# A change to a kernel

A Trainium2 kernel in Tile. Each change is traced through the code before it is run; then its result is given, and at the end why.

## The inputs

From the reference program:

~~~python
D_MODEL = 1024
BATCH = 1
SEQ = 512
DEPTH = 2
GRID_W = 64
CTX_LEN = 256
N_MIXERS = 2
BLK = 128
WINDOW = 128
ROPE_BASE = 10000.0
EPS = 1e-6
NEG_INF = -1e30
A_HEADS = 16
A_KV_HEADS = 4
A_GROUP = A_HEADS // A_KV_HEADS
A_HEAD_DIM = 64
A_WIDTH = A_HEADS * A_HEAD_DIM
A_KV_WIDTH = A_KV_HEADS * A_HEAD_DIM
A_IN = A_WIDTH + 2 * A_KV_WIDTH + A_WIDTH
B_HEADS = 16
B_NOPE = 64
B_ROPE = 32
B_V = 64
B_Q_RANK = 256
B_KV_RANK = 128
B_WIDTH = B_HEADS * B_V
B_IN = B_Q_RANK + B_KV_RANK + B_ROPE + B_WIDTH
DEPTH_2 = 1
NA_W = D_MODEL // 2
NA_HEAD_DIM = 64
NA_HEADS = NA_W // NA_HEAD_DIM
NA_KH = 8
NA_KW = 16
ML_W = D_MODEL // 2
ML_HEADS = 4
ML_HEAD_DIM = ML_W // ML_HEADS
MIX_W = NA_W + ML_W
ML_CHUNK = 64
CONV_W = 5
IN_SPLITS = (NA_W,) * 4 + (ML_W,) * 5 + (ML_HEADS,) * 4
IN_W = 4 * NA_W + 5 * ML_W + 4 * ML_HEADS
_drawn_inputs = setup_inputs
def setup_inputs(seed=0):
    out = dict(first_inputs(seed))
    for name, value in second_inputs(seed + 1).items():
        if name != "x":
            out[name + "_2"] = value
    return out
def setup_inputs(seed=0):
    import zlib
    import numpy as np
    out = dict(_drawn_inputs(seed))
    spreads = {}
    factors = {'norm_g_0': 8.0,
     'ada_b_0': 3.476,
     'a_sinks_0': 8.0,
     'norm_g_1': 8.0,
     'ada_b_1': 4.908,
     'b_q_norm_1': 8.0,
     'b_kv_norm_1': 8.0,
     'final_g': 2.801,
     'b_ada_2': 4.155,
     'norm_w_2': 2.695,
     'conv_b_2': 58.921,
     'rpb_2': 8.0,
     'ml_norm_w_2': 3.666}
    for name, (base, spread) in spreads.items():
        noise = np.random.default_rng([zlib.crc32(name.encode()), seed]).standard_normal(out[name].shape)
        drawn = base * np.exp(spread * noise) if base else spread * noise
        out[name] = __import__('jax').numpy.asarray(drawn.astype(out[name].dtype))
    for name, factor in factors.items():
        out[name] = (out[name] * factor).astype(out[name].dtype)
    return out
~~~

## The kernel

This version passes the check below. Parts that the changes do not touch are left out, as marked.

~~~python
from collections import deque
from contextlib import ExitStack
from itertools import chain
import numpy as np
import concourse.bass as bass
import concourse.tile as tile
from concourse import mybir
from concourse._compat import with_exitstack
F32 = mybir.dt.float32
F32R = mybir.dt.float32r
I32 = mybir.dt.int32
AF = mybir.ActivationFunctionType
ALU = mybir.AluOpType
AX = mybir.AxisListType
PSUM = bass.MemoryType.PSUM
DRAM = bass.MemoryType.DRAM
P = 128
D = 1024
T = 512
C = 256
TC = T + C
KT = D // P
EPS = 1e-6
NEG = -1e30
MAGIC = float(0x5F3759DF)
URGENT = 300
V_G0, V_B0, V_G1, V_B1, V_G2, V_B2, V_C, V_CC, V_C2 = 0, 8, 32, 40, 64, 72, 96, 104, 112
NV1 = 120
U_BIN, U_CB, U_CW, U_ML, U_QN, U_KN = 0, 36, 44, 84, 88, 90
NV2 = 91
# ... lines 31 to 38 stand in the diff
    ps = ctx.enter_context(tc.tile_pool(name="ps", bufs=2, space=PSUM))
    dr = ctx.enter_context(tc.tile_pool(name="dr", bufs=1, space=DRAM))
    phases = []
    def open_phase(name, keep=0):
        close_phase(keep)
        st = ExitStack()
        phases.append((st, st.enter_context(tc.tile_pool(name=name, bufs=2))))
    def close_phase(keep=0):
        while len(phases) > keep:
            phases.pop()[0].close()
    n_ = [0]
    def t_(shape, dt, tag, bufs=None, pool=sb):
        n_[0] += 1
        return pool.tile(list(shape), dt, tag=tag, name=f"{tag}_{n_[0]}", bufs=bufs)
    def w_(shape, dt, tag, bufs=None, level=-1):
        return t_(shape, dt, tag, bufs, phases[level][1])
    def spt():
        return t_([P, 1024], F32, "s", 2, ps)
    def tpt(shape=(P, 512)):
        return t_(shape, F32, "t", 2, ps)
    def opt(shape=(P, 512)):
        return t_(shape, F32, "o", 1, ps)
    wide = [2, 0]
    def acc(shape=(P, 512)):
# ... lines 63 to 67 left out
        return opt(shape) if turn == "o" else t_(shape, F32, "acc", 1, ps)
    def dram(shape, name):
        return dr.tile(list(shape), F32, tag=name, name=name)
    ident = t_([P, P], F32, "ident", 1, cp)
    nc.sync.dma_start(out=ident, in_=A["ident"])
# ... lines 73 to 75 left out
    for src, dst, n in (("vec1", v1, NV1), ("vec2", v2, NV2)):
        st = w_([n, P], F32, "vst", 2)
        nc.scalar.dma_start(out=st, in_=A[src])
        pt = tpt((P, P))
        PE.transpose(out=pt[:, 0:n], in_=st, identity=ident[0:n, 0:n])
        V.tensor_copy(out=dst, in_=pt[:, 0:n])
    sel = t_([P, 2 + 2 * P], F32, "sel", 1, cp)
    nc.scalar.dma_start(out=sel, in_=A["sel"])
    sinkb = t_([P, 16], F32, "sinkb", 1, cp)
    nc.scalar.dma_start(out=sinkb, in_=A["sinks"].partition_broadcast(P))
    nsink = t_([P, 16], F32, "nsink", 1, cp)
    sc = w_([P, 24], F32, "sc", 1)
    S.activation(out=sc, in_=v1[:, V_C:V_C + 24], func=AF.Tanh, scale=0.5)
    V.scalar_tensor_tensor(out=sc, in0=sc, scalar=1.0, in1=v1[:, V_C:V_C + 24], op0=ALU.add, op1=ALU.mult)
# ... lines 90 to 92 left out
        V.tensor_scalar(out=cst[:, :, :, r],
                        in0=sc[:, 8 * r:8 * r + 8].unsqueeze(2).to_broadcast([P, KT, 16]),
                        scalar1=0.5, scalar2=None, op0=ALU.mult)
    V.tensor_scalar(out=cst2, in0=sc[:, 16:24].unsqueeze(2).to_broadcast([P, KT, 32]),
                    scalar1=0.5, scalar2=None, op0=ALU.mult)
# ... lines 98 to 109 left out
        V.tensor_scalar(out=i, in0=v.bitcast(I32), scalar1=1, scalar2=None, op0=ALU.arith_shift_right)
        nv = t_([P, n], F32, f"nw_n{n}", 2)
        V.tensor_scalar(out=nv, in0=v, scalar1=-0.5, scalar2=None, op0=ALU.mult)
        j = t_([P, n], I32, f"nw_j{n}", 2)
        V.tensor_scalar(out=j, in0=i, scalar1=-1.0, scalar2=MAGIC, op0=ALU.mult, op1=ALU.add)
# ... lines 115 to 132 left out
        V.tensor_scalar(out=v, in0=sq[:, 0:1], scalar1=sq[:, 1:2], scalar2=EPS, op0=ALU.add, op1=ALU.add)
    def soon(n=URGENT):
        return tc.high_priority(offset=n)
    def copy(e, out, in_):
        if e is S:
            S.copy(out=out, in_=in_)
        else:
            e.tensor_copy(out=out, in_=in_)
    def split_into(hi, lo, src, he=V, le=G):
        copy(he, hi, src)
        le.tensor_tensor(out=lo, in0=src, in1=fv(hi), op=ALU.subtract)
# ... lines 144 to 156 left out
    def wsplit(src, shape):
        hi = t_(shape, F32R, "wh", 4)
        lo = t_(shape, F32R, "wl", 4)
        split_into(hi, lo, src, w_hi[0], G)
# ... lines 161 to 168 left out
    def mm3(o, pairs, first=True, last=True):
        n = len(pairs)
        for i, ((ah, al), (bh, bl)) in enumerate(pairs):
            PE.matmul(out=o, lhsT=ah, rhs=bh, start=(first and i == 0), stop=False)
            PE.matmul(out=o, lhsT=ah, rhs=bl, start=False, stop=False)
            PE.matmul(out=o, lhsT=al, rhs=bh, start=False, stop=(last and i == n - 1))
    class HT:
        def __init__(self, with_ctx):
            self.lat = t_([P, 2, KT, T], F32R, "hT", 1)
            self.ctx = t_([P, 2, KT, C], F32R, "hTc", 1) if with_ctx else None
        def block(self, part, k0, n, b):
            if b < 4:
                return self.lat[:, part, k0:k0 + n, b * P:(b + 1) * P]
            return self.ctx[:, part, k0:k0 + n, (b - 4) * P:(b - 3) * P]
        def toks(self, k, t0, n):
            if t0 < T:
                return tuple(self.lat[:, i, k, t0:t0 + n] for i in range(2))
            return tuple(self.ctx[:, i, k, t0 - T:t0 - T + n] for i in range(2))
# ... lines 187 to 232 left out
    class Ada:
# ... lines 234 to 237 left out
        def rows(self, raw):
            n = raw[0].shape[2]
            o = acc((P, n))
            for r in range(2):
                for j in range(4):
                    PE.matmul(out=o[32 * j:32 * j + 32, :], lhsT=self.stat[:, 4 * r + j], rhs=raw[r][:, j, :],
                              start=(r == 0), stop=(r == 1), tile_position=(0, 32 * j))
            R = t_([P, 512], F32, "adaR", 1)
            S.copy(out=R[:, 0:n], in_=o)
            return R
        def cols(self, raw, c0):
# ... lines 249 to 251 left out
            for s in range(n):
                PE.matmul(out=pc[:, 2 * s:2 * s + 2], lhsT=R[:, s * P:(s + 1) * P], rhs=sel[:, 0:2],
                          start=True, stop=True)
            k0 = c0 // P
            b0 = self.bcol + k0
            V.tensor_tensor(out=self.mod[:, k0:k0 + n, :], in0=pc.rearrange("p (s r) -> p s r", s=n),
                            in1=v1[:, b0:b0 + n].unsqueeze(2).to_broadcast([P, n, 2]), op=ALU.add)
# ... lines 259 to 263 left out
        def job_cols(self, n):
            raw = raw_w(self.w[:, n * 256:(n + 1) * 256])
            yield 0
            self.cols(raw, n * 256)
            yield 1.5
# ... lines 269 to 272 left out
        def job_gates(self, n):
            raw = raw_w(self.w[:, 2048 + n * 256:2304 + n * 256])
            yield 0
            R = self.rows(raw)
            for r, gt in enumerate(self.gates):
                pg = acc((P, 256))
                PE.matmul(out=pg, lhsT=sel[:, 2 + r * P:2 + (r + 1) * P], rhs=R[:, 0:256], start=True, stop=True)
                g = gt[:, n * 256:n * 256 + 256]
                V.tensor_tensor(out=g, in0=g, in1=pg, op=ALU.add)
            yield 1.5
    def norm_T(x, rs, ht, b, ada, r):
        for half in range(2):
# ... lines 285 to 287 left out
            pt = tpt()
            for q in range(4):
                PE.transpose(out=pt[:, q * P:(q + 1) * P], in_=xs[:, q * P:(q + 1) * P], identity=ident)
            for q in range(4):
                k = half * 4 + q
                gc, bc = ada.gs[:, k, r:r + 1], ada.mod[:, k, r:r + 1]
                if half:
                    S.activation(out=hf[:, q, :], in_=pt[:, q * P:(q + 1) * P], func=AF.Identity, scale=gc, bias=bc)
                else:
                    V.tensor_scalar(out=hf[:, q, :], in0=pt[:, q * P:(q + 1) * P], scalar1=gc, scalar2=bc,
                                    op0=ALU.mult, op1=ALU.add)
            split_into(ht.block(0, 4 * half, 4, b), ht.block(1, 4 * half, 4, b), hf, *((V, G) if half else (S, V)))
# ... lines 300 to 313 left out
        V.stream_shuffle(out=sh[r0:r1], in_=x, mask=mask)
        G.tensor_tensor(out=sh[r0:r1], in0=sh[r0:r1], in1=tab[r0:r1, 1], op=ALU.mult)
        V.tensor_tensor(out=x, in0=x, in1=tab[r0:r1, 0], op=ALU.mult)
        V.tensor_tensor(out=x, in0=x, in1=sh[r0:r1], op=ALU.add)
# ... lines 318 to 320 left out
    def job_gate_T(store, w_ap, ht, segs, bias=None):
        w = split_T(raw_c(w_ap))
        yield 0
        sg = w_([P, sum(n for _, n in segs)], F32, "sg", 2)
        for t0, n in segs:
# ... lines 326 to 338 left out
            yield n / 98.0
        store["sg"] = sg
    def transpose_split(dst_h, dst_l, tt, n):
        S.copy(out=dst_h[:, 0:n], in_=tt[:, 0:n])
        V.tensor_tensor(out=dst_l[:, 0:n], in0=tt[:, 0:n], in1=fv(dst_h[:, 0:n]), op=ALU.subtract)
    def halves(dst, o_lo, o_hi):
        S.mul(out=dst, in_=o_hi, mul=0.5)
        V.scalar_tensor_tensor(out=dst, in0=o_lo, scalar=0.5, in1=dst, op0=ALU.mult, op1=ALU.add)
    def job_wo(store, w_ap):
        raw = [raw_k(w_ap, k) for k in range(2)]
        store["w"] = [[wsplit(r[:, h * 512:h * 512 + 512], [P, 512]) for h in range(2)] for r in raw]
        yield 0
# ... lines 351 to 354 left out
    def out_proj(w_ap, w, O, nb, gate_of, x_src, done, post, early):
        w = list(w)
        for k in range(2, KT):
# ... lines 358 to 360 left out
            split_into(hi, lo, r, S, G if k % 3 == 2 else V)
# ... lines 362 to 365 left out
        def finish(b, o, xt):
            sq = t_([P, 2], F32, "sqf", 4)
            for h in range(2):
# ... lines 369 to 371 left out
                V.tensor_tensor(out=xt[:, cs], in0=xt[:, cs], in1=y, op=ALU.add)
                S.activation(out=y, in_=xt[:, cs], func=AF.Square, scale=float(D ** -0.5), accum_out=sq[:, h:h + 1])
            v = t_([P, 2], F32, "vf", 4)
            V.tensor_scalar(out=v[:, 0:1], in0=sq[:, 0:1], scalar1=sq[:, 1:2], scalar2=EPS, op0=ALU.add, op1=ALU.add)
            done(b, xt, v)
        def products(group):
            big = [(b, spt(), t_([P, D], F32, "wr", 3)) for b in group]
            for b, o, xt in big:
                nc.scalar.dma_start(out=xt, in_=x_src(b))
            for k in range(KT):
                for b, o, xt in big:
# ... lines 383 to 386 left out
        for b in range(nb):
            finish(*cur.pop(0))
            if not cur and b + 1 < nb:
# ... lines 390 to 392 left out
        post(nb - 1)
    ada0 = Ada(0, A["ada_w_0"], A["ada_b_0"], cst1, V_B0, V_G0)
    ada1 = Ada(1, A["ada_w_1"], A["ada_b_1"], cst1, V_B1, V_G1)
    ada2 = Ada(2, A["w_ada_2"], A["b_ada_2"], cst2, V_B2, V_G2)
    o0_d = dram((2, D, TC), "o0_d")
    o1_d = dram((2, D, T), "o1_d")
    o2_d = dram((2, D, T), "o2_d")
    def put_o(o_dram, O, c, t0, src):
        n = src.shape[1]
        if O is not None:
            split_into(*O.toks(c, t0, n), src, S, G)
            return
        os = w_([P, 2, n], F32R, "os", 1)
        split_into(os[:, 0], os[:, 1], src, S, G)
        nc.sync.dma_start(out=o_dram[:, c * P:(c + 1) * P, t0:t0 + n].rearrange("a p t -> p a t"), in_=fv(os))
    def get_o(o_dram, O, c):
        for t, t0, n in ((O.lat, 0, T), (O.ctx, T, C)):
# ... lines 410 to 415 left out
    w0 = A["a_w_in_0"]
    KK, VV = {}, []
# ... lines 418 to 423 left out
    def job_k0(c, halved=False):
        w = split_T(raw_c(w0[:, 1024 + c * P:1024 + (c + 1) * P]))
        yield 0
        st = None
        if halved:
            st = half_T(w)
            yield 0
        kf = w_([P, TC], F32, "qf", 2)
        for t0, n in SEGS:
            o = proj_T(w, ht, t0, n, st)
            with soon():
                S.copy(out=kf[:, t0:t0 + n], in_=o)
            yield n / 98.0
        do_rope(kf[:, 0:T], rope0, M16, 0, P)
        for e in range(2):
            kk = w_([P, 2, TC], F32R, "kk", 3)
            a, z = 64 * e, 64 - 64 * e
            split_into(kk[a:a + 64, 0, :], kk[a:a + 64, 1, :], kf[a:a + 64])
            nc.sync.dma_start(out=fv(kk[z:z + 64]), in_=fv(kk[a:a + 64]))
            KK[2 * c + e] = kk
    def job_q0(c, halved=False):
        w = split_T(raw_c(w0[:, P * c:P * c + P]))
        yield 0
        st = None
        if halved:
            st = half_T(w)
            yield 0
        qf = w_([P, TC], F32, "qf", 2)
        for t0, n in SEGS:
            o = proj_T(w, ht, t0, n, st)
            with soon():
                S.mul(out=qf[:, t0:t0 + n], in_=o, mul=0.125)
            yield n / 98.0
        do_rope(qf[:, 0:T], rope0, M16, 0, P)
        q = w_([P, 2, TC], F32R, "q", 2)
        for e in range(2):
            a, z = 64 * e, 64 - 64 * e
            split_into(q[a:a + 64, e, :], q[z:z + 64, e, :], qf[a:a + 64], S, V)
        un0[c]["q"] = q
    X = []
    for b in range(6):
        xt = w_([P, D], F32, "x", 6)
        nc.sync.dma_start(out=xt, in_=A["x"][b * P:(b + 1) * P] if b < 4 else A["ctx"][(b - 4) * P:(b - 3) * P])
        X.append(xt)
# ... lines 468 to 479 left out
    xT = w_([P, KT, TC], F32, "xT", 1)
    for b, xt in enumerate(X):
        v = t_([P, 1], F32, "v1", 2)
        meansq(xt, v)
        V.tensor_scalar(out=xt, in0=xt, scalar1=rsqrt(v, 1), scalar2=None, op0=ALU.mult)
        for half in range(2):
            pt = tpt()
            for q in range(4):
                k = half * 4 + q
                PE.transpose(out=pt[:, q * P:(q + 1) * P], in_=xt[:, k * P:(k + 1) * P], identity=ident)
            copy(S if half else V, xT[:, 4 * half:4 * half + 4, b * P:(b + 1) * P],
                 pt.rearrange("p (k t) -> p k t", k=4))
    wide[0] = 1
    ht = HT(True)
    for half in range(2):
        for c0 in (512 * half, 1024 + 512 * half):
            ada0.cols(raws[c0], c0)
        for k in range(4 * half, 4 * half + 4):
            for (t0, n), r in zip(SEGS, range(2)):
                x_ = xT[:, k, t0:t0 + n]
                gc, bc = ada0.gs[:, k, r:r + 1], ada0.mod[:, k, r:r + 1]
                if r:
                    S.activation(out=x_, in_=x_, func=AF.Identity, scale=gc, bias=bc)
                else:
                    V.tensor_scalar(out=x_, in0=x_, scalar1=gc, scalar2=bc, op0=ALU.mult, op1=ALU.add)
                hi, lo = ht.toks(k, t0, n)
                split_into(hi, lo, x_, S, G if (k + r) % 2 else V)
# ... lines 507 to 512 left out
    nc.scalar.dma_start(out=rope0, in_=A["ropeA"])
    mask0 = w_([P, 896], F32, "mask", 1)
    nc.scalar.dma_start(out=mask0, in_=A["maskA"])
# ... lines 516 to 521 left out
    def job_v0():
        wv = split_N(raw_w(w0[:, 1280:1536]))
        yield 0
        for b in range(6):
            o = proj_N(wv, ht, b, 256).rearrange("p (h d) -> p h d", h=4)
            vv = w_([P, 4, 2, 64], F32R, "v", 6)
            split_into(vv[:, :, 0, :], vv[:, :, 1, :], o, S, V)
            VV.append(vv)
            yield 2.6
    def attend0(c):
        kv = c // 2
        q, kk = un0[c]["q"], KK[kv]
        for bp in range(3):
            op = opt((P, 512)).rearrange("p (b e q) -> p b e q", b=2, e=2)
            for bi in range(2):
                b = 2 * bp + bi
                q0 = b * P
                lo_b, hi_b = (max(b - 1, 0), min(b + 1, 3)) if b < 4 else (0, -1)
                nl = (hi_b - lo_b + 1) * P
                if b == 3:
                    segs, c0, m0 = [(256, T, C), (512, lo_b * P, nl)], 256, 0
                    keyb = [4, 5] + list(range(lo_b, hi_b + 1))
                else:
                    segs, c0 = ([(512 - nl, lo_b * P, nl)] if nl else []) + [(512, T, C)], 512 - nl
                    m0 = {0: 3 * P, 1: 2 * P, 2: 2 * P}.get(b, 0)
                    keyb = list(range(lo_b, hi_b + 1)) + [4, 5]
                nk = len(keyb) * P
                nm = t_([P, 2], F32, "nm", 4)
                dn = t_([P, 2], F32, "dn", 4)
                es = t_([P, 2], F32, "es", 4)
                pp = []
                for e in range(2):
                    s_ = spt()
                    for (sc0, k0, n) in segs:
                        for part in range(2):
                            PE.matmul(out=s_[:, sc0:sc0 + n], lhsT=q[:, e, q0:q0 + P], rhs=kk[:, part, k0:k0 + n],
                                      start=(part == 0), stop=(part == 1))
                    pt = w_([P, 640], F32, "p", 6)
                    h = 2 * c + e
                    V.tensor_tensor_reduce(out=pt[:, 0:nk], in0=s_[:, c0:c0 + nk], in1=mask0[:, m0:m0 + nk],
                                           scale=-1.0, scalar=nsink[:, h:h + 1], op0=ALU.add, op1=ALU.min,
                                           accum_out=nm[:, e:e + 1])
                    S.activation(out=pt[:, 0:nk], in_=pt[:, 0:nk], func=AF.Exp, scale=-1.0,
                                 bias=nm[:, e:e + 1], accum_out=dn[:, e:e + 1])
                    pp.append(pt)
                V.tensor_tensor(out=es, in0=nm, in1=sinkb[:, 2 * c:2 * c + 2], op=ALU.add)
                S.activation(out=es, in_=es, func=AF.Exp)
                V.tensor_tensor(out=dn, in0=dn, in1=es, op=ALU.add)
                V.reciprocal(out=dn, in_=dn)
                for e in range(2):
                    normalise(pp[e][:, 0:nk], dn[:, e:e + 1], nk, G if e else V)
                oo = op[:, bi].rearrange("p e q -> p (e q)")
                for k2 in range(0, len(keyb), 2):
                    kbs = keyb[k2:k2 + 2]
                    tt = tpt()
                    for kj in range(len(kbs)):
                        for e in range(2):
                            PE.transpose(out=tt[:, (2 * kj + e) * P:(2 * kj + e + 1) * P],
                                         in_=pp[e][:, (k2 + kj) * P:(k2 + kj + 1) * P], identity=ident)
                    ph = w_([P, 512], F32R, "pth", 4)
                    pl = w_([P, 512], F32R, "ptl", 4)
                    transpose_split(ph, pl, tt, 256 * len(kbs))
                    for kj, kb in enumerate(kbs):
                        vt = VV[kb][:, kv].rearrange("p a d -> p (a d)")
                        for x_, part in enumerate((ph, pl)):
                            PE.matmul(out=oo, lhsT=vt, rhs=part[:, kj * 256:kj * 256 + 256],
                                      start=(k2 + kj == 0 and x_ == 0), stop=(k2 + kj == len(keyb) - 1 and x_ == 1))
                yield 3.2 if b < 4 else 1.4
            og = w_([P, 2, P], F32, "og", 6)
            for e in range(2):
                a, z = 64 * e, 64 - 64 * e
                halves(og[a:a + 64], op[a:a + 64, :, e, :], op[z:z + 64, :, e, :])
            pending.append((c, bp, og.rearrange("p b q -> p (b q)")))
# ... lines 595 to 600 left out
    def gate0(c):
        while pending and pending[0][0] <= c:
            c_, bp, og = pending.popleft()
            G.tensor_tensor(out=og, in0=og, in1=un0[c_]["sg"][:, bp * 256:bp * 256 + 256], op=ALU.mult)
            put_o(o0_d, O, c_, bp * 256, og)
            if c < 7:
                break
    def normalise(p_, r, n, e):
        if e is G:
            G.tensor_tensor(out=p_, in0=p_, in1=r.to_broadcast([P, n]), op=ALU.mult)
        elif e is S:
            S.mul(out=p_, in_=p_, mul=r)
        else:
            V.tensor_scalar(out=p_, in0=p_, scalar1=r, scalar2=None, op0=ALU.mult)
    def resume(job):
        yield 0
        yield from job
# ... lines 618 to 623 left out
    for c in range(8):
# ... lines 625 to 629 left out
        if c == 7:
            fill.add("wo", 0, job_wo(wo, A["a_w_o_0"]))
# ... lines 632 to 637 left out
        weave(attend0(c), 15.6, fill, ("u", c) if c < 7 else None)
    wide[0] = 1
    open_phase("lr")
    w1 = A["b_w_in_1"]
    cqT = [w_([P, 2, T], F32R, f"cq{i}", 1) for i in range(2)]
    ckvT = [w_([P, TC], F32R, f"ckv{i}", 1) for i in range(2)]
    krf = w_([P, TC], F32, "krf", 1)
    open_phase("wo0", 1)
    def wide_w(c0, cols):
        n = sum(cols)
        hl = [[w_([P, 4, n], F32R, t, 2) for t in ("wah", "wal")] for _ in range(2)]
        at = 0
        for m in cols:
            raw = raw_w(c0[:, at:at + m])
            for h in range(2):
                split_into(hl[h][0][:, :, at:at + m], hl[h][1][:, :, at:at + m], raw[h], S, G)
            at += m
        return lambda k, a=0: (hl[k // 4][0][:, k % 4, a:], hl[k // 4][1][:, k % 4, a:])
    wa = []
    def x_src0(b):
        return A["x"][b * P:(b + 1) * P] if b < 4 else A["ctx"][(b - 4) * P:(b - 3) * P]
# ... lines 659 to 664 stand in the diff
        V.scalar_tensor_tensor(out=lo, in0=src, scalar=col, in1=fv(hi), op0=ALU.mult, op1=ALU.subtract)
    def ranks(b):
        a0 = 0 if b < 4 else 256
        n = 416 - a0
        kv = 256 - a0
        o = acc((P, n))
        mm3(o, [(O.toks(k, b * P, P), wa[0](k, a0)) for k in range(KT)])
        sq = t_([P, 2], F32, "sqr", 4)
        xn = w_([P, 416], F32, "xn", 1)
        if b < 4:
            S.activation(out=xn[:, 0:256], in_=o[:, 0:256], func=AF.Square, scale=1 / 16.0, accum_out=sq[:, 1:2])
        S.activation(out=xn[:, kv:kv + P], in_=o[:, kv:kv + P], func=AF.Square, scale=float(P ** -0.5),
                     accum_out=sq[:, 0:1])
        m = 2 if b < 4 else 1
        V.tensor_scalar(out=sq[:, 0:m], in0=sq[:, 0:m], scalar1=EPS, scalar2=None, op0=ALU.add)
        rs = rsqrt(sq[:, 0:m], m)
        if b < 4:
            V.tensor_scalar(out=xn[:, 0:256], in0=o[:, 0:256], scalar1=rs[:, 1:2], scalar2=None, op0=ALU.mult)
        V.tensor_scalar(out=xn[:, kv:kv + P], in0=o[:, kv:kv + P], scalar1=rs[:, 0:1], scalar2=None, op0=ALU.mult)
        S.copy(out=xn[:, kv + P:n], in_=o[:, kv + P:n])
        pt = tpt()
        for k in range(kv // P + 1):
            PE.transpose(out=pt[:, k * P:(k + 1) * P], in_=xn[:, k * P:(k + 1) * P], identity=ident)
        PE.transpose(out=pt[0:32, 384:512], in_=xn[:, kv + P:n], identity=ident)
        ts = slice(b * P, (b + 1) * P)
        for k in range(kv // P):
            scale_split(cqT[0][:, k, ts], cqT[1][:, k, ts], pt[:, k * P:(k + 1) * P], qng[:, k:k + 1])
        scale_split(ckvT[0][:, ts], ckvT[1][:, ts], pt[:, kv:kv + P], v2[:, U_KN:U_KN + 1])
        S.copy(out=krf[64:96, ts], in_=pt[0:32, 384:512])
    out_proj(A["a_w_o_0"], wo["w"], O, 6, lambda b: ada0.gates[0 if b < 4 else 1], x_src0, done0, ranks,
# ... lines 695 to 699 left out
    nc.scalar.dma_start(out=rope1, in_=A["ropeB"])
    do_rope(krf[64:96, 0:T], rope1, M8, 64, 96)
    KT1 = [w_([96, 2, TC], F32R, "kt", 4) for _ in range(4)]
    split_into(KT1[0][64:96, 0, :], KT1[0][64:96, 1, :], krf[64:96])
    for i in (1, 2, 3):
        nc.sync.dma_start(out=fv(KT1[i][64:96]), in_=fv(KT1[0][64:96]))
    Q1 = t_([P, 4, 2, T], F32R, "hTc", 1)
    grp = {}
    un1 = [{} for _ in range(8)]
    def job_group1(g):
        rq = t_([P, 2, 384], F32, "wr", 3)
        nc.sync.dma_start(out=rq, in_=A["b_w_uq_1"][:, 384 * g:384 * g + 384].rearrange("(k p) f -> p k f", p=P))
        rk = t_([P, 512], F32, "wr", 3)
        nc.sync.dma_start(out=rk, in_=A["b_w_ukv_1"][:, 512 * g:512 * g + 512])
        yield 0
        rq4 = rq.rearrange("p k (h x) -> p k h x", x=96)
        wq = [w_([P, 2, 256], F32R, t, 1) for t in ("wqh", "wql")]
        split_into(wq[0].rearrange("p k (h x) -> p k h x", x=64), wq[1].rearrange("p k (h x) -> p k h x", x=64),
                   rq4[:, :, :, 0:64])
        wr_ = [t_([P, 2, P], F32R, t, 4) for t in ("wh", "wl")]
        split_into(wr_[0].rearrange("p k (h x) -> p k h x", x=32), wr_[1].rearrange("p k (h x) -> p k h x", x=32),
                   rq4[:, :, :, 64:96])
        wk = [w_([P, 2, 4, 64], F32R, t, 1) for t in ("wkh", "wkl")]
        split_into(wk[0], wk[1], rk.rearrange("p (h t x) -> p t h x", t=2, x=64))
# ... lines 724 to 730 stand in the diff
        split_into(qr[0], qr[1], qrf)
        grp[g] = (wq, wkf, qr)
        yield 1.3
    def job_pair1(c):
        yield 0
        g, p2 = divmod(c, 2)
        wq, wkf, qr = grp[g]
        cs = slice(p2 * P, (p2 + 1) * P)
        ks, qs = [], []
        for e in range(2):
            ks.append(KT1[(2 * c + e) % 4])
            q = Q1[0:96, (2 * c + e) % 4]
            for i in range(2):
                hq = 2 * p2 + e
                nc.sync.dma_start(out=fv(q[64:96, i, :]), in_=fv(qr[i][32 * hq:32 * hq + 32]))
            qs.append(q)
        for t0, n in SEGS:
            o = acc((P, n))
            mm3(o, [((wkf[0][:, 0, cs], wkf[1][:, 0, cs]), (ckvT[0][:, t0:t0 + n], ckvT[1][:, t0:t0 + n]))])
            for e in range(2):
                split_into(ks[e][0:64, 0, t0:t0 + n], ks[e][0:64, 1, t0:t0 + n], o[64 * e:64 * e + 64], S, V)
            yield 1.0
        o = acc()
        mm3(o, [((wq[0][:, k, cs], wq[1][:, k, cs]), (cqT[0][:, k], cqT[1][:, k])) for k in range(2)])
# ... lines 755 to 779 stand in the diff
                    for k0, n in SEGS:
# ... lines 781 to 818 stand in the diff
        fill.add(("pair", c), 4.5, job_pair1(c))
    add_pair(0)
    for c in range(8):
        if c < 7:
            add_pair(c + 1)
        fill.add(("u", c), 5.2, job_gate_T(un1[c], w1[:, 416 + P * c:544 + P * c], ht, SEGS[:1]))
        if c == 7:
            fill.add("wo", 0, job_wo(wo, A["b_w_o_1"]))
        fill.add("a", 1.5, ada2.job_cols(c))
        if 3 <= c < 7:
            fill.add("g", 1.5, ada1.job_gates(c - 3))
    wide[0] = 2
    fill.until(("pair", 0))
    wide[0] = 0
    w_hi[0] = S
    O = None
    for c in range(8):
        weave(attend1(c), 18.0, fill, ("u", c) if c < 7 else None)
    w_hi[0] = V
    wide[0] = 1
    open_phase("wo1")
    w2 = A["w_in_2"]
    bcol = lambda c: v2[:, U_BIN + c:U_BIN + c + 1]
    vnat_d = dram((T, D), "vnat_d")
    fg = w_([P, D], F32, "fg", 1)
    nc.scalar.dma_start(out=fg, in_=A["final_g"].partition_broadcast(P))
    bv = w_([P, 512], F32, "bv", 1)
    nc.scalar.dma_start(out=bv, in_=A["b_in"][1024:1536].partition_broadcast(P))
    wv = []
    def done1(b, xt, v):
        V.tensor_tensor(out=xt, in0=xt, in1=fg, op=ALU.mult)
        vz = t_([P, 1], F32, "vz", 2)
        meansq(xt, vz)
        V.tensor_scalar(out=vz, in0=vz, scalar1=EPS, scalar2=None, op0=ALU.subtract)
        V.scalar_tensor_tensor(out=v[:, 1:2], in0=v[:, 0:1], scalar=EPS, in1=vz, op0=ALU.mult, op1=ALU.add)
        r = rsqrt(v, 2)
        norm_T(xt, r[:, 1:2], O, b, ada2, 0)
        for h in range(2):
# ... lines 857 to 862 stand in the diff
        vf = w_([P, 512], F32, "y", 6)
        V.tensor_tensor(out=vf, in0=o, in1=bv, op=ALU.add)
        vh = w_([P, 8, 2, 64], F32R, "vh", 1)
        split_into(vh[:, :, 0, :], vh[:, :, 1, :], vf.rearrange("p (h d) -> p h d", h=8), S, V)
        nc.sync.dma_start(out=vnat_d[b * P:(b + 1) * P, :], in_=fv(vh).rearrange("p h a d -> p (h a d)"))
    out_proj(A["b_w_o_1"], wo["w"], O, 4, lambda b: ada1.gates[0], lambda b: x1_d[b * P:(b + 1) * P, :], done1,
             na_values, lambda: wv.append(wide_w(w2[:, 1024:1536], (256, 256))))
    ht = O
    open_phase("ml1")
    open_phase("na", 1)
    ada2.open_gates(1)
    negm_d = dram((8, T), "negm_d")
    gcol = t_([P, 4, 64], F32, "gcol", 1, cp)
    fcol = t_([P, 4, 64], F32, "fcol", 1, cp)
    def job_rows():
        rg_ = w_([P, KT, 16], F32, "rgate", 1)
        nc.sync.dma_start(out=rg_, in_=w2[:, 4608:4624].rearrange("(k p) f -> p k f", p=P))
        wgh = []
        for i in range(2):
            hl = [t_([P, 4, P], F32R, t, 4) for t in ("wh", "wl")]
            wz = w_([P, 4, P], F32, "qf", 2)
# ... lines 884 to 886 left out
            split_into(hl[0], hl[1], wz)
            wgh.append(hl)
        gb = t_([P, 1], F32, "gb", 1, cp)
        nc.scalar.dma_start(out=gb, in_=A["b_gate"])
        yield 0
        o = proj_T(lambda k: (wgh[k // 4][0][:, k % 4], wgh[k // 4][1][:, k % 4]), ht, 0, T)
        pre = w_([P, T], F32, "ptl", 2)
        S.activation(out=pre, in_=o, func=AF.Identity, bias=gb)
        fg_ = w_([64, T], F32, "pth", 2)
        S.copy(out=fg_, in_=pre[64:128])
        la = w_([64, T], F32, "ptl", 2)
        V.scalar_tensor_tensor(out=la, in0=fg_, scalar=-1.0, in1=fg_, op0=ALU.mult, op1=ALU.max)
        S.activation(out=la, in_=la, func=AF.Exp, scale=-1.0)
        S.activation(out=la, in_=la, func=AF.Ln, bias=1.0)
        V.scalar_tensor_tensor(out=fg_, in0=fg_, scalar=0.0, in1=la, op0=ALU.min, op1=ALU.subtract)
        ones = w_([64, T], F32, "qf", 2)
        G.memset(ones, 1.0)
        Bt = w_([64, T], F32, "pth", 2)
# ... lines 905 to 909 left out
        V.tensor_tensor(out=gt_, in0=pre[0:64], in1=Bt, op=ALU.subtract)
# ... lines 911 to 913 left out
        V.tensor_tensor(out=Bt, in0=Bt, in1=Mt, op=ALU.add)
        S.activation(out=Bt, in_=Bt, func=AF.Exp, scale=-1.0)
        V.tensor_scalar(out=Mt, in0=Mt, scalar1=-1.0, scalar2=None, op0=ALU.mult)
        for i in range(2):
            nc.sync.dma_start(out=negm_d[4 * i:4 * i + 4, :], in_=Mt[32 * i:32 * i + 4, :])
        for src, dst in ((gt_, gcol), (Bt, fcol)):
            pt = tpt((P, 4 * 64))
            for b in range(4):
                PE.transpose(out=pt[:, 64 * b:64 * b + 64], in_=src[:, b * P:(b + 1) * P], identity=ident[0:64, 0:64])
            V.tensor_copy(out=dst, in_=pt.rearrange("p (b r) -> p b r", b=4))
        yield 5.2
    nmask = w_([P, 80], F32, "nmask", 1)
    nc.scalar.dma_start(out=nmask, in_=A["maskN"])
    WIN = [(0, 24), (8, 32), (24, 32), (40, 24)]
    un2 = [{} for _ in range(4)]
    VW = t_([P, 2, 8, 2, P], F32, "hTc", 1)
    def job_nq(c):
        w = split_T(raw_c(w2[:, P * c:P * c + P]))
        yield 0
        o = proj_T(w, ht, 0, T)
        qf = w_([P, T], F32, "qf", 2)
        S.activation(out=qf.rearrange("p (j r c) -> p r j c", j=4, r=8),
                     in_=o.rearrange("p (r j c) -> p r j c", r=8, j=4), func=AF.Identity, scale=0.125,
                     bias=qb8[:, c:c + 1])
        q = w_([P, 2, T], F32R, "q", 2)
        for e in range(2):
            a, z = 64 * e, 64 - 64 * e
            split_into(q[a:a + 64, e, :], q[z:z + 64, e, :], qf[a:a + 64], S, V)
        un2[c]["q"] = q
        yield 5.2
    def job_nk(c):
        w = split_T(raw_c(w2[:, 512 + P * c:640 + P * c]))
        yield 0
        o = proj_T(w, ht, 0, T)
        kf = w_([P, T], F32, "qf", 2)
        S.activation(out=kf, in_=o, func=AF.Identity, bias=bcol(4 + c))
        kks = []
        for e in range(2):
            kk = w_([P, 2, T], F32R, "kk", 3)
            a, z = 64 * e, 64 - 64 * e
            split_into(kk[a:a + 64, 0, :], kk[a:a + 64, 1, :], kf[a:a + 64])
            nc.sync.dma_start(out=fv(kk[z:z + 64]), in_=fv(kk[a:a + 64]))
            kks.append(kk)
        yield 5.2
        un2[c]["k"] = kks
    def attend2(c):
        braw = w_([P, 2, 8, 32], F32, "braw", 1)
        for r in range(8):
            nc.scalar.dma_start(out=braw[16 * r:16 * r + 16], in_=A["rpb"][:, 2 * c:2 * c + 2, 7 - r:15 - r, :])
        bm = [w_([P, 2, 8, n], F32, f"bm{n}_{i}", 1) for i, n in enumerate((24, 32, 24))]
        for i, (w0_, n, m0) in enumerate(((8, 24, 0), (0, 32, 24), (0, 24, 56))):
            for e in range(2):
                G.tensor_tensor(out=bm[i][:, e], in0=braw[:, e, :, w0_:w0_ + n],
                                in1=nmask[:, m0:m0 + n].unsqueeze(1).to_broadcast([P, 8, n]), op=ALU.add)
        vw = []
        for j, (c0, wd) in enumerate(WIN):
            for hh in range(2):
                vt = VW[:, c % 2, 2 * j + hh]
                src = vnat_d.rearrange("(r c) f -> r c f", c=64)[4 * hh:4 * hh + 4, c0:c0 + wd,
                                                                  256 * c:256 * c + 256]
                nc.sync.dma_start(out=vt[0:4 * wd].rearrange("p e d -> p (e d)"), in_=src)
                vw.append(vt)
        q, kks = un2[c]["q"], un2[c]["k"]
        og = w_([P, T], F32, "og", 1)
        og4 = og.rearrange("p (r j c) -> p j r c", r=8, j=4)
        for jp in range(2):
            op = opt().rearrange("p (j e q) -> p j e q", j=2, e=2)
            for ji in range(2):
                j = 2 * jp + ji
                c0, wd = WIN[j]
                nk = 8 * wd
                s_ = spt()
                nm = t_([P, 2], F32, "nm", 4)
                dn = t_([P, 2], F32, "dn", 4)
                pt = w_([P, 2, 256], F32, "p", 2)
                bmj = bm[{0: 0, 3: 2}.get(j, 1)]
                for e in range(2):
                    so = s_[:, 512 * e:512 * e + nk]
                    for part in range(2):
                        PE.matmul(out=so, lhsT=q[:, e, j * P:(j + 1) * P],
                                  rhs=kks[e][:, part].rearrange("p (r c) -> p r c", c=64)[:, :, c0:c0 + wd],
                                  start=(part == 0), stop=(part == 1))
                    V.tensor_tensor_reduce(out=pt[:, e, 0:nk], in0=so, in1=bmj[:, e].rearrange("p r w -> p (r w)"),
                                           scale=-1.0, scalar=3e38, op0=ALU.add, op1=ALU.min,
                                           accum_out=nm[:, e:e + 1])
                    S.activation(out=pt[:, e, 0:nk], in_=pt[:, e, 0:nk], func=AF.Exp, scale=-1.0,
                                 bias=nm[:, e:e + 1], accum_out=dn[:, e:e + 1])
                V.reciprocal(out=dn, in_=dn)
                G.tensor_tensor(out=pt[:, :, 0:nk], in0=pt[:, :, 0:nk],
                                in1=dn.unsqueeze(2).to_broadcast([P, 2, nk]), op=ALU.mult)
                tt = tpt()
                kc = 4 * wd
                for e in range(2):
                    for hh in range(2):
                        PE.transpose(out=tt[0:kc, (2 * hh + e) * P:(2 * hh + e + 1) * P],
                                     in_=pt[:, e, hh * kc:(hh + 1) * kc], identity=ident)
                ph = w_([P, 512], F32R, "pth", 2)
                pl = w_([P, 512], F32R, "ptl", 2)
                transpose_split(ph[0:kc], pl[0:kc], tt[0:kc], 512)
                for e in range(2):
                    for hh in range(2):
                        for x_, part in enumerate((ph, pl)):
                            cs = slice((2 * hh + e) * P, (2 * hh + e + 1) * P)
                            PE.matmul(out=op[:, ji, e], lhsT=vw[2 * j + hh][0:kc, e].bitcast(F32R),
                                      rhs=part[0:kc, cs], start=(hh == 0 and x_ == 0), stop=(hh == 1 and x_ == 1))
                yield 1.8
            for e in range(2):
                a, z = 64 * e, 64 - 64 * e
                dst = og4[a:a + 64, 2 * jp:2 * jp + 2]
                src = [op[s:s + 64, :, e, :].rearrange("p j (r c) -> p j r c", r=8) for s in (a, z)]
                for ji in range(2):
                    halves(dst[:, ji], src[0][:, ji], src[1][:, ji])
# ... lines 1026 to 1031 stand in the diff
        c0 = 2048 + 512 * i + P * h
        w = split_T(raw_c(w2[:, c0:c0 + P]))
        yield 0
        o = proj_T(w, ht, 0, T)
        up = w_([P, T + 4], F32, "up", 1)
        G.memset(up[:, 0:2], 0.0)
        G.memset(up[:, T + 2:T + 4], 0.0)
        S.activation(out=up[:, 2:T + 2], in_=o, func=AF.Identity, bias=bcol(16 + f))
        cv = w_([P, T], F32, "cv", 1)
        cw = lambda j: v2[:, U_CW + 8 * j + f:U_CW + 8 * j + f + 1]
        V.tensor_scalar(out=cv, in0=up[:, 0:T], scalar1=cw(0), scalar2=v2[:, U_CB + f:U_CB + f + 1],
                        op0=ALU.mult, op1=ALU.add)
        for j in range(1, 5):
            V.scalar_tensor_tensor(out=cv, in0=up[:, j:j + T], scalar=cw(j), in1=cv, op0=ALU.mult, op1=ALU.add)
        th = w_([P, T], F32, "zb", 1)
        S.activation(out=th, in_=cv, func=AF.Tanh, scale=0.5)
        V.scalar_tensor_tensor(out=cv, in0=th, scalar=1.0, in1=cv, op0=ALU.add, op1=ALU.mult)
        hi = w_([P, T], F32R, f"mq{i}h", 2, 0)
        lo = w_([P, T], F32R, f"mq{i}l", 2, 0)
        sc_ = 0.5 if i == 0 else 0.5 * P ** -0.5
        S.mul(out=hi, in_=cv, mul=sc_)
        V.scalar_tensor_tensor(out=lo, in0=cv, scalar=sc_, in1=fv(hi), op0=ALU.mult, op1=ALU.subtract)
        MQ[i][h] = (hi, lo)
        yield 5.2
    bmoz = [w_([P, 512], F32, "bmoz", 2, 0) for _ in range(2)]
    for i in range(2):
        nc.scalar.dma_start(out=bmoz[i], in_=A["b_in"][3072 + 512 * i:3584 + 512 * i].partition_broadcast(P))
    one2 = t_([P, 4, 2], F32, "one2", 1, cp)
    G.memset(one2, 1.0)
    def job_mv(half):
        w = split_N(raw_w(w2[:, 3072 + 256 * half:3328 + 256 * half]))
        yield 0
        for b in range(4):
# ... lines 1065 to 1068 left out
            split_into(d[:, :, 0:P], d[:, :, P:2 * P], vf.rearrange("p (h d) -> p h d", h=2), S, V)
            if half == 0:
                V.tensor_copy(out=MV[b][:, :, 256:258], in_=one2)
            yield 2.6
# ... lines 1073 to 1076 left out
    def job_o(half):
        w = split_N(raw_w(w2[:, 3584 + 256 * half:3840 + 256 * half]))
        yield 0
        for b in range(4):
# ... lines 1081 to 1086 left out
            yield 2.6
# ... lines 1088 to 1109 left out
    def scores2(h):
# ... lines 1111 to 1118 left out
        for i in range(4):
# ... lines 1120 to 1132 left out
            ph = w_([P, 640], F32R, "mph", 5)
            pl = w_([P, 640], F32R, "mpl", 5)
            split_into(ph, pl, wt, S, G)
            PM.append((ph, pl))
            yield 0.9
        PM2[h] = PM
    def head2(h):
# ... lines 1140 to 1145 left out
        for b in range(4):
            for d in range(2):
                o = opt((P, 258))
                srcs = range(0, b + 1) if d == 0 else range(b, 4)
                for n, i in enumerate(srcs):
                    c0 = (b - i) * P if d == 0 else (T - i * P) + b * P
                    for x_ in range(2):
                        PE.matmul(out=o, lhsT=PM[i][x_][:, c0:c0 + P], rhs=MV[i][:, h],
                                  start=(n == 0 and x_ == 0), stop=(n == len(srcs) - 1 and x_ == 1))
                dn = t_([P, 1], F32, "mdn", 4)
                V.tensor_tensor(out=dn, in0=o[:, 256:257], in1=fcol[:, b, 32 * d + h:32 * d + h + 1], op=ALU.max)
                V.scalar_tensor_tensor(out=dn, in0=o[:, 256:257], scalar=-1.0, in1=dn, op0=ALU.mult, op1=ALU.max)
                V.reciprocal(out=dn, in_=dn)
                hx = w_([P, P], F32, "hx", 4)
                S.mul(out=hx, in_=o[:, 0:P], mul=dn)
                V.scalar_tensor_tensor(out=hx, in0=o[:, P:2 * P], scalar=dn, in1=hx, op0=ALU.mult, op1=ALU.add)
                if d == 0:
                    h0 = hx
            hd = hd4[:, b]
            G.tensor_tensor(out=hd, in0=h0, in1=hx, op=ALU.add)
            G.tensor_tensor(out=hd, in0=hd, in1=SO[b][:, fs], op=ALU.mult)
            bs = t_([P, 6], F32, "bst", 4)
            V.bn_stats(out=bs, in_=hd)
            V.bn_aggr(out=ba[:, b], in_=bs)
            yield 1.0
        v4 = t_([P, 4], F32, "v4", 2)
        V.tensor_scalar(out=v4, in0=ba[:, :, 1], scalar1=EPS, scalar2=None, op0=ALU.add)
        rs = rsqrt(v4, 4)
        for b in range(4):
            V.tensor_scalar(out=hd4[:, b], in0=hd4[:, b], scalar1=ba[:, b, 0:1], scalar2=rs[:, b:b + 1],
                            op0=ALU.subtract, op1=ALU.mult)
        tt = tpt()
        for b in range(4):
            PE.transpose(out=tt[:, b * P:(b + 1) * P], in_=hd4[:, b], identity=ident)
        fill.until(("z", h))
# ... lines 1181 to 1186 stand in the diff
    fill.add(("mv", 0), 10.4, job_mv(0))
    add_conv(1)
    add_z(0)
    fill.add(("o", 1), 10.4, job_o(1))
    add_conv(2)
    add_z(1)
    fill.add(("mv", 1), 10.4, job_mv(1))
    add_conv(3)
    add_z(2)
    add_z(3)
    fill.add("wo", 0, job_wo(wo, A["w_out_2"]))
    for n in range(4):
        fill.add("g", 1.5, ada2.job_gates(n))
    weave(scores2(0), 3.6, fill, ("conv", 1))
    weave(chain(head2(0), scores2(1)), 8.4, fill, ("conv", 2))
    weave(chain(head2(1), scores2(2)), 8.4, fill, ("conv", 3))
    weave(chain(head2(2), scores2(3)), 8.4, fill, ("z", 3))
    open_o(o2_d, False)
    weave(head2(3), 4.8, fill, None)
    wide[0] = 1
    open_phase("wo2")
    fg = w_([P, D], F32, "fg", 1)
    nc.scalar.dma_start(out=fg, in_=A["final_norm_w_2"].partition_broadcast(P))
    def done2(b, xt, v):
        r = rsqrt(v[:, 0:1], 1)
        for h in range(2):
            cs = slice(h * 512, h * 512 + 512)
            V.scalar_tensor_tensor(out=xt[:, cs], in0=xt[:, cs], scalar=r, in1=fg[:, cs], op0=ALU.mult, op1=ALU.mult)
            nc.sync.dma_start(out=out[b * P:(b + 1) * P, cs], in_=xt[:, cs])
    out_proj(A["w_out_2"], wo["w"], O, 4, lambda b: ada2.gates[0], lambda b: x2_d[b * P:(b + 1) * P, :], done2,
             lambda b: None, lambda: None)
    close_phase()
def _tables():
    def axial(rot):
# ... lines 1221 to 1228 left out
        cos, sn = np.cos(ang).astype(np.float32).T, np.sin(ang).astype(np.float32).T.copy()
# ... lines 1230 to 1248 left out
    return {"maskN": np.concatenate(parts, axis=1), "ident": np.eye(P, dtype=np.float32), "sel": sel, "ropeA": axial(64), "ropeB": axial(32),
            "maskA": mask_a}
def _layout(i):
    f = lambda n: np.asarray(i[n], dtype=np.float32)
    rows = lambda *ns: np.concatenate([f(n).reshape(-1, P) for n in ns], axis=0)
    arrays = dict(_tables())
# ... lines 1255 to 1265 left out
    arrays["ctx"] = f("ctx")[0]
# ... lines 1267 to 1274 left out
def kernel(**inputs):
# ... lines 1276 to 1283 left out
    with tile.TileContext(nc, schedule_with_timeline_sim=True) as tc:
        hybrid_dit_kernel(tc, aps, out[0])
    r = run_bass_kernel_spmd(nc, [arrays], core_ids=[0])
    return r.results[0]["out_0_dram"]
~~~

## The check

Each version is built for the chip and then run in the instruction-level simulator with its race detector on. The run must end, and the outputs must be finite and agree with the reference within bounds. A version can fail by a data race, a semaphore race, a deadlock, NaN or inf, wrong values, a read of memory that it has not written, or a refusal by the build. The simulator fills memory that was never written with NaN and refuses most reads of bytes that still belong to an earlier tile. Tile gives a tile its slot at its first write; tiles of one tag take their slots in the order in which the code first writes them, while other ready work may be reordered; a deadlock over slots is found when the kernel is built.

## Change 1, to the kernel above

~~~diff
--- before.py
+++ after.py
@@ -31,8 +31,9 @@
 def fv(ap):
     return ap.bitcast(F32)
 @with_exitstack
-def hybrid_dit_kernel(ctx: ExitStack, tc: tile.TileContext, A: dict, out: bass.AP):
+def hybrid_dit_kernel(ctx: ExitStack, tc: tile.TileContext, A: dict, out: bass.AP, dbg=None):
     nc = tc.nc
+    dbg = dbg or {}
     V, S, G, PE = nc.vector, nc.scalar, nc.gpsimd, nc.tensor
     cp = ctx.enter_context(tc.tile_pool(name="cp", bufs=1))
     sb = ctx.enter_context(tc.tile_pool(name="sb", bufs=2))
@@ -659,6 +660,12 @@
     def done0(b, xt, v):
         if b < 4:
             nc.scalar.dma_start(out=x1_d[b * P:(b + 1) * P, :], in_=xt)
+        if "x1" in dbg:
+            if b < 4:
+                nc.sync.dma_start(out=dbg["x1"][b * P:(b + 1) * P], in_=xt)
+        if "ctx1" in dbg:
+            if b >= 4:
+                nc.sync.dma_start(out=dbg["ctx1"][(b - 4) * P:(b - 3) * P], in_=xt)
         norm_T(xt, rsqrt(v[:, 0:1], 1), O, b, ada1, 0 if b < 4 else 1)
     def scale_split(hi, lo, src, col):
         S.mul(out=hi, in_=src, mul=col)
@@ -724,7 +731,7 @@
         wkf = [x.rearrange("p t h x -> p t (h x)") for x in wk]
         o = acc()
         mm3(o, [((wr_[0][:, k], wr_[1][:, k]), (cqT[0][:, k], cqT[1][:, k])) for k in range(2)])
-        qrf = w_([P, TC], F32, "p", 4)[:, 0:T]
+        qrf = w_([P, TC], F32, "p", 7)[:, 0:T]
         S.copy(out=qrf, in_=o)
         do_rope(qrf, rope1, M8, 0, P)
         qr = [w_([P, T], F32R, f"qr{i}", 1) for i in range(2)]
@@ -755,25 +762,24 @@
         for e in range(2):
             split_into(qs[e][0:64, 0, :], qs[e][0:64, 1, :], o[64 * e:64 * e + 64], S, V)
         yield 1.3
-        vv = w_([P, 6, 2, 2, 64], F32R, "v", 2)
+        vv = w_([P, 6, P], F32, "v", 2)
         for b0, nb in ((0, 4), (4, 2)):
             o = acc((P, P * nb))
             for b in range(b0, b0 + nb):
                 mm3(o[:, (b - b0) * P:(b - b0 + 1) * P],
                     [((ckvT[0][:, b * P:(b + 1) * P], ckvT[1][:, b * P:(b + 1) * P]), (wkf[0][:, 1, cs], wkf[1][:, 1, cs]))])
-            split_into(vv[:, b0:b0 + nb, :, 0, :], vv[:, b0:b0 + nb, :, 1, :],
-                       o.rearrange("p (b h d) -> p b h d", b=nb, h=2), S, V)
+            S.copy(out=vv[:, b0:b0 + nb, :], in_=o.rearrange("p (b f) -> p b f", b=nb))
             yield 0.2 * nb
         un1[c].update(q=qs, k=ks, v=vv)
     def attend1(c):
         u = un1[c]
+        vv = u["v"]
         og = w_([P, T], F32, "og", 1)
-        for e in range(2):
-            Q, K, VG = u["q"][e], u["k"][e], u["v"]
-            h = 2 * c + e
-            op = opt()
-            for qp in range(2):
-                pp = []
+        op = opt()
+        for qp in range(2):
+            pp = []
+            for e in range(2):
+                Q, K = u["q"][e], u["k"][e]
                 for qi in range(2):
                     q0 = (2 * qp + qi) * P
                     s_ = spt()
@@ -781,38 +787,35 @@
                         for i, (a, b) in enumerate(((0, 0), (0, 1), (1, 0))):
                             PE.matmul(out=s_[:, k0:k0 + n], lhsT=Q[:, a, q0:q0 + P], rhs=K[:, b, k0:k0 + n],
                                       start=(i == 0), stop=(i == 2))
-                    nm = t_([P, 1], F32, "nm", 4)
-                    dn = t_([P, 1], F32, "dn", 4)
-                    pt = w_([P, TC], F32, "p", 4)
+                    nm = t_([P, 1], F32, "nm", 6)
+                    dn = t_([P, 1], F32, "dn", 6)
+                    pt = w_([P, TC], F32, "p", 7)
                     V.tensor_reduce(out=nm, in_=s_[:, 0:TC], axis=AX.X, op=ALU.max, negate=True)
                     S.activation(out=pt, in_=s_[:, 0:TC], func=AF.Exp, bias=nm, accum_out=dn)
                     V.reciprocal(out=dn, in_=dn)
                     normalise(pt, dn, TC, G)
                     pp.append(pt)
-                oo = op[:, qp * 256:qp * 256 + 256]
-                for k2 in range(0, 6, 2):
-                    tt = tpt()
-                    for kj in range(2):
-                        for qi in range(2):
-                            PE.transpose(out=tt[:, (2 * kj + qi) * P:(2 * kj + qi + 1) * P],
-                                         in_=pp[qi][:, (k2 + kj) * P:(k2 + kj + 1) * P], identity=ident)
-                    ph = w_([P, 512], F32R, "pth", 3)
-                    pl = w_([P, 512], F32R, "ptl", 3)
-                    transpose_split(ph, pl, tt, 512)
-                    for kj in range(2):
-                        vt = VG[:, k2 + kj, e].rearrange("p a d -> p (a d)")
-                        for x_, part in enumerate((ph, pl)):
-                            PE.matmul(out=oo, lhsT=vt, rhs=part[:, kj * 256:kj * 256 + 256],
-                                      start=(k2 + kj == 0 and x_ == 0), stop=(k2 + kj == 5 and x_ == 1))
-                yield 4.5
-            a = 64 * e
-            z = 64 - a
-            halves(og[a:a + 64], op[a:a + 64], op[z:z + 64])
+                    yield 1.2
+            for kb in range(6):
+                tt = tpt()
+                for i in range(4):
+                    PE.transpose(out=tt[:, i * P:(i + 1) * P], in_=pp[i][:, kb * P:(kb + 1) * P], identity=ident)
+                ph = w_([P, 512], F32, "pth", 4)
+                copy(V if kb % 2 else S, ph, tt)
+                for e in range(2):
+                    PE.matmul(out=op[64 * e:64 * e + 64, qp * 256:qp * 256 + 256], lhsT=vv[:, kb, 64 * e:64 * e + 64],
+                              rhs=ph[:, e * 256:e * 256 + 256], start=(kb == 0), stop=(kb == 5),
+                              tile_position=(0, 64 * e))
+                if kb % 2:
+                    yield 1.4
+        S.copy(out=og, in_=op)
         fill.until(("u", c))
         if c == 7:
             open_o(o1_d, False)
         G.tensor_tensor(out=og, in0=og, in1=u["sg"], op=ALU.mult)
         put_o(o1_d, O, c, 0, og)
+        if "og1" in dbg:
+            nc.sync.dma_start(out=dbg["og1"][c * P:(c + 1) * P, :], in_=og)
     def add_pair(c):
         if c % 2 == 0:
             fill.add(("grp", c // 2), 1.3, job_group1(c // 2))
@@ -857,6 +860,8 @@
             y = w_([P, 512], F32, "y", 6)
             S.mul(out=y, in_=xt[:, h * 512:h * 512 + 512], mul=r[:, 0:1])
             nc.scalar.dma_start(out=x2_d[b * P:(b + 1) * P, h * 512:h * 512 + 512], in_=y)
+            if "x2" in dbg:
+                nc.sync.dma_start(out=dbg["x2"][b * P:(b + 1) * P, h * 512:h * 512 + 512], in_=y)
     def na_values(b):
         o = acc()
         mm3(o, [(O.toks(k, b * P, P), wv[0](k)) for k in range(KT)])
@@ -1026,6 +1031,8 @@
         fill.until(("u", c))
         G.tensor_tensor(out=og, in0=og, in1=un2[c]["sg"], op=ALU.mult)
         put_o(o2_d, O, c, 0, og)
+        if "cat" in dbg:
+            nc.sync.dma_start(out=dbg["cat"][c * P:(c + 1) * P, :], in_=og)
     MQ = [[None] * 4 for _ in range(2)]
     def job_conv(i, h):
         f = 4 * i + h
@@ -1181,6 +1188,8 @@
         om = w_([P, T], F32, "om", 1)
         V.scalar_tensor_tensor(out=om, in0=tt, scalar=mlw[:, h:h + 1], in1=un3[h]["sg"], op0=ALU.mult, op1=ALU.mult)
         put_o(o2_d, O, 4 + h, 0, om)
+        if "cat" in dbg:
+            nc.sync.dma_start(out=dbg["cat"][(4 + h) * P:(5 + h) * P, :], in_=om)
     def add_z(h):
         fill.add(("z", h), 5.2, job_gate_T(un3[h], w2[:, 4096 + P * h:4224 + P * h], ht, SEGS[:1],
                                           (bcol(32 + h), hb[:, 32 + h:33 + h])))
~~~

### Trace

1. The hunks in order.
   - Signature: adds `dbg=None`, then `dbg = dbg or {}`.
   - `done0`: two guarded DMAs out of `xt`.
   - `job_group1`: tag "p" goes from 4 to 7 buffers.
   - `job_pair1`: `vv` becomes `[P, 6, P]` F32 under tag "v", filled by `S.copy` in place of a hi/lo split.
   - `attend1`, scores: one `op` per `c` instead of one per `e`; `nm` and `dn` ask for 6 buffers; "p" asks for 7; four probability tiles per `qp`.
   - `attend1`, values: a loop over `kb`, one F32 `ph` ("pth", 4), no "ptl", and two column-tiled matmuls into halves of one bank.
   - `attend1`, end: `halves(...)` becomes `S.copy(out=og, in_=op)`.
   - Guarded DMAs for og1, x2 and cat.

2. Debug DMAs. The call is `hybrid_dit_kernel(tc, aps, out[0])`, so `dbg` is `{}` and every `"..." in dbg` is false. No instruction is added.

3. Space. "p" grows by 3 × 768 × 4 = 9216 bytes. "v" was 6·2·2·64·4 = 6144 bytes per slot and is now 3072, so two slots save 6144. "pth" plus "ptl" was 6 × 2048 = 12288 bytes and is now 4 × 2048 = 8192, saving 4096. The net is −1024 bytes before the few bytes of `nm` and `dn`. Growth is nil, and the sum stops there.

4. Buffer counts. Do `nm` and `dn` with 6 here and 4 in `attend0` and `attend2` matter? Each `nm` is written by `tensor_reduce` and read by the Exp. Each `dn` is written by the Exp's accumulator, inverted, and read by `normalise`. Neither needs more than one or two live tiles, so 4 or 6 slots both suffice. What the builder does with two counts for one tag is not printed, and no verdict rests on it.

5. Slots of "p". At `qp=0`, four tiles take slots 0–3. At `qp=1`, the first three take 4–6 and the fourth waits for the first tile of `qp=0`. Its last reader is the transpose at `kb=5`, which comes earlier in the code and needs nothing from `qp=1`. A `qrf` from `job_group1` may fall between; its readers are the rope and the split, which do not wait for later probability tiles. Seven slots cover four live tiles plus one `qrf`, so no cycle forms.

6. Who writes `vv`? For `(0,4)`, `o` is `(P,512)`, viewed as 4 × 128, into `vv[:, 0:4, :]`. For `(4,2)`, `o` is `(P,256)`, into `vv[:, 4:6, :]`. All six blocks are written before `un1[c].update(... v=vv)`, and `attend1(c)` reads `u["v"]` after the pair job. ScalarE reading PSUM and writing SBUF is legal. With two slots, pair `c+1` fills one while `c` reads the other.

7. Indices of the value loop. `pp` is appended as (e0,qi0), (e0,qi1), (e1,qi0), (e1,qi1). Transpose `i` puts `pp[i]` at columns `i*128`, so e0 holds ph columns 0–255 and e1 holds 256–511, which is what `rhs=ph[:, e * 256:e * 256 + 256]` reads. At kb=0 the key columns are 0–127, at kb=3 384–511, at kb=5 640–767; `TC` is 768. The stationary slice `vv[:, kb, 64*e:64*e+64]` is head `e`'s 64 value columns for key block `kb`. Output rows 64e..64e+63 and columns qp·256 onward match og's layout. This indexing is right.

8. Accumulation bits. Could `start` for e=1 wipe e=0's partial sum in the shared bank? The Trainium skill (PSUM) states that a first matmul clears bits over the whole bank, but only on the 32-partition quadrants it writes. For e=0 those are quadrants 0–1, for e=1 quadrants 2–3, so the groups are independent. At `qp=1, kb=0` the clear also covers columns 0–255, but their group stopped at kb=5 of `qp=0`, and clearing touches bits, not data. Closed by that rule.

9. Tile positions. The output starts at partition 0 or 64, and `tile_position=(0, 64 * e)` equals that start. Both matmuls use the same row tile with all 128 contraction rows, so the row-tile collision in one bank is not met. Both operands are F32, a matched pair.

10. PSUM slots. `op` holds the one "o" slot through both `qp` trips until `S.copy`. The next `op` waits on that copy, which waits on earlier matmuls. `tt` has two slots, each freed by its copy on V or S. `acc`'s turn choice is on omitted lines; `wide[0] = 0` is unchanged during these weaves.

11. Scale of `og`. The removed `halves` does `S.mul(out=dst, in_=o_hi, mul=0.5)` and then `in0=o_lo, scalar=0.5 ... add`, giving 0.5·(rows a + rows z). The old stationary operand was [V hi | V lo], so the two row groups were P·Vhi and P·Vlo. Their sum is the full P·V, not something to average. The old `og` was therefore 0.5·P·V.

12. Does the new path restore that 0.5? `vv` is `S.copy` of `o`, unscaled. `dn` is a plain reciprocal, `normalise` is unchanged, `ph` is a plain copy, and `og` is `S.copy` of `op`. The new `og` is 1.0·P·V, twice the old one.

13. Does the consumer change? `G.tensor_tensor(out=og, in0=og, in1=u["sg"], op=ALU.mult)` is untouched, and so are `job_gate_T` and its call. The omitted gate lines need not be known: the same `sg` times a doubled `og` is a doubled product. The code's own pattern at `sc` (tanh of half, plus one, times x, with 0.5 applied later) fits a gate that is doubled.

14. Effect downstream. Doubled `og` goes through `put_o` into `O`, and `out_proj` forms the mixer output, which `V.tensor_tensor(out=xt[:, cs], in0=xt[:, cs], in1=y, op=ALU.add)` adds to an undoubled residual. A later norm cannot divide out a factor carried by only one of two summands. The gated branch is likely not a small term.

15. Weighing. Slots, bits, indices and legality all close. The lost 0.5 is certain on every schedule, finite, and reaches the output through x2. The forecast is wrong values, with a small remainder for a builder objection to the differing buffer counts.

Verdict before the run: it gives wrong values (chance of passing: 4 in 100).

### Result

The version was refused by the build.

~~~text
AssertionError: In a pool, same tags must have the same bufs, align_bytes and offset, but bufs 6 != 4 or align_bytes 32 != 32 or offset None != None for nm
  line 839, in hybrid_dit_kernel: weave(attend1(c), 18.0, fill, ("u", c) if c < 7 else None)
  line 226, in weave: for c in main:
  line 790, in attend1: nm = t_([P, 1], F32, "nm", 6)
  line 53, in t_: return pool.tile(list(shape), dt, tag=tag, name=f"{tag}_{n_[0]}", bufs=bufs)
~~~

## Trying a fix

The message compares two counts for tag "nm" in one pool: 6 is the new request at line 790, 4 the count already held by the tag; 32 and None agree. `t_` defaults to `pool=sb`, and `attend0` built its "nm" and "dn" tiles there with 4 before `attend1` runs. The change raised both in `attend1`, so "dn" on the next line would fail the same way. `attend2` also asks for 4, so the repair restores 4 in `attend1` alone; no more than one score tile's pair is needed at once. The build stopped before any value was computed, so the fault of steps 11 and 12 is still there: `S.copy(out=og, in_=op)` drops the 0.5 of `halves`. The copy must carry it. "p" is 7 at both printed places of its phase.

~~~diff
--- before.py
+++ after.py
@@ -788,6 +788,6 @@
                             PE.matmul(out=s_[:, k0:k0 + n], lhsT=Q[:, a, q0:q0 + P], rhs=K[:, b, k0:k0 + n],
                                       start=(i == 0), stop=(i == 2))
-                    nm = t_([P, 1], F32, "nm", 6)
-                    dn = t_([P, 1], F32, "dn", 6)
+                    nm = t_([P, 1], F32, "nm", 4)
+                    dn = t_([P, 1], F32, "dn", 4)
                     pt = w_([P, TC], F32, "p", 7)
                     V.tensor_reduce(out=nm, in_=s_[:, 0:TC], axis=AX.X, op=ALU.max, negate=True)
@@ -809,5 +809,5 @@
                 if kb % 2:
                     yield 1.4
-        S.copy(out=og, in_=op)
+        S.mul(out=og, in_=op, mul=0.5)
         fill.until(("u", c))
         if c == 7:
~~~

With 4 the counts match `attend0` and `attend2`. Each `nm` ends at its Exp and each `dn` at `normalise`, neither waiting for a later score tile, so four slots form no cycle. `mul=0.5` gives `og` the scale that the unchanged `sg` had before. No space is added. The remaining risk is a fault that the early refusal hid, in the column-tiled F32 matmuls or in seven slots of "p"; steps 5, 8 and 9 hold, so it weighs little. Chance of passing: 87 in 100.

The patched version passed the check.

The run confirms that the count of 4 in `attend1` with the scaled copy passes, on the simulator and not on a chip. The patch cures the fault for the check. It gives up the two extra slots each for `nm` and `dn`; the new value loop and the seven slots of "p" stay. Raising the count at all three printed sites is another place to mend. No run tested the `mul=0.5` line alone.

## Why change 1 failed

In one pool, all tiles of a tag share one set of slots, so every request must name the same `bufs`. `t_` defaults to `pool=sb`, which `close_phase` does not close, so a count registered in `attend0` still binds in `attend1`. Before the change all three printed sites agreed. Tag "p" may differ between `attend0`, `attend1` and `attend2` because `w_` takes the pool of an open phase and their phases differ; within one phase its counts must agree, as the two printed sevens do.

The second rule: a rewrite of an evacuation must leave the value that an unchanged consumer reads at the same scale, whichever line carries the factor.

On a chip. The build refuses this version, so no program exists and nothing reaches a chip.

The trace in hindsight. Step 4 had the place in hand and left it. It asked whether 6 here and 4 in `attend0` and `attend2` matter, tested only how many tiles are live, and wrote that what the builder does with two counts "is not printed, and no verdict rests on it". The verdict did rest on it: step 15 kept the refusal as a small remainder, and the refusal is what came. Step 15's claim that legality closes was therefore false, and step 4's that 6 slots would suffice holds for the live tiles but does not answer whether the two counts may differ. The live-tile count in step 4 was still of use, since it shows why 4 slots suffice in the patched version.

Steps 11 to 14 found a second fault, the lost 0.5. The patched version has `S.mul(out=og, in_=op, mul=0.5)`, which fits that reasoning. No run shows the wrong values: the build stopped first, and no version ran with the counts mended and the factor still lost.

To carry over. When a change edits the `bufs` of a tag, find which pool the helper allocates from and compare the count at every other request of that tag in that same pool, including functions the change does not touch.
